# A change to a kernel

A Trainium2 kernel in Tile. Each change is traced through the code before it is run; then its result is given, and at the end why.

## The inputs

From the reference program:

~~~python
D_MODEL = 1024
BATCH = 1
SEQ = 256
DEPTH = 2
PLE_DIM = 256
D_FF = 2816
NORM_EPS = 1e-6
NEG_INF = -1e30
NUM_BUCKETS = 32
MAX_DISTANCE = 128
A_HEADS = 4
A_HEAD_DIM = 64
A_QBLOCK = 128
B_HEADS = 8
B_GROUPS = 2
B_REP = B_HEADS // B_GROUPS
B_HEAD_DIM = 64
B_CMP_LEN = 32
B_CMP_STRIDE = 16
B_CMP_HIDDEN = 256
B_SEL_BLOCK = 64
B_SEL_TOPK = 16
B_WINDOW = 512
B_QBLOCK = 64
B_SEL_FORCE = 1e6
C_HEADS = 8
C_GROUPS = 2
C_REP = C_HEADS // C_GROUPS
C_HEAD_DIM = 64
C_WINDOW = 128
C_QBLOCK = 128
A_WIDTH = A_HEADS * 2 * A_HEAD_DIM
B_WIDTH = B_HEADS * B_HEAD_DIM
B_KV = B_GROUPS * B_HEAD_DIM
C_WIDTH = C_HEADS * C_HEAD_DIM
C_KV = C_GROUPS * C_HEAD_DIM
N_BIAS_HEADS = A_HEADS + B_HEADS + C_HEADS
IN_SPLITS = (A_WIDTH, A_WIDTH, A_WIDTH,
             B_WIDTH, B_KV, B_KV, B_KV, B_KV, B_KV, B_KV, 3 * B_HEADS,
             C_WIDTH, C_KV, C_KV,
             D_MODEL, D_MODEL, D_MODEL)
kernel_name = "hybrid_diff_nsa_swa_macaron_trunk"
def setup_inputs(seed: int = 0) -> dict:
    key = jax.random.key(seed)
    ks = jax.random.split(key, 20)
    def nrm(k, shape, scale):
        return jax.random.normal(k, shape, jnp.float32) * scale
    return {
        'x': nrm(ks[0], (BATCH, SEQ, D_MODEL), 1.0),
        'p': nrm(ks[1], (DEPTH, BATCH, SEQ, PLE_DIM), 1.0),
        'norm_g': 1.0 + nrm(ks[2], (DEPTH, 4, D_MODEL), 0.05),
        'ffn1_wi': nrm(ks[3], (DEPTH, D_MODEL, 2 * D_FF), D_MODEL ** -0.5),
        'ffn1_wo': nrm(ks[4], (DEPTH, D_FF, D_MODEL), D_FF ** -0.5),
        'w_in': nrm(ks[5], (DEPTH, D_MODEL, D_IN), D_MODEL ** -0.5),
        'diff_lambda': nrm(ks[6], (DEPTH, 4, A_HEAD_DIM), 0.1),
        'diff_subln': 1.0 + nrm(ks[7], (DEPTH, 2 * A_HEAD_DIM), 0.05),
        'nsa_cmp_pos': nrm(ks[8], (DEPTH, 2, B_CMP_LEN, B_HEAD_DIM), 0.1),
        'nsa_cmp_w1': nrm(ks[9], (DEPTH, 2, B_CMP_LEN * B_HEAD_DIM, B_CMP_HIDDEN), (B_CMP_LEN * B_HEAD_DIM) ** -0.5),
        'nsa_cmp_w2': nrm(ks[10], (DEPTH, 2, B_CMP_HIDDEN, B_HEAD_DIM), B_CMP_HIDDEN ** -0.5),
        'swa_sinks': nrm(ks[11], (DEPTH, C_HEADS), 0.5),
        'w_branch': nrm(ks[12], (DEPTH, 3, A_WIDTH, D_MODEL), A_WIDTH ** -0.5),
        'w_out': nrm(ks[13], (DEPTH, D_MODEL, D_MODEL), D_MODEL ** -0.5),
        'ffn2_wi': nrm(ks[14], (DEPTH, D_MODEL, 2 * D_FF), D_MODEL ** -0.5),
        'ffn2_wo': nrm(ks[15], (DEPTH, D_FF, D_MODEL), D_FF ** -0.5),
        'w_ple': nrm(ks[16], (DEPTH, PLE_DIM, D_MODEL), PLE_DIM ** -0.5),
        'w_ple_gate': nrm(ks[17], (DEPTH, D_MODEL, D_MODEL), D_MODEL ** -0.5),
        'rel_bias': nrm(ks[18], (NUM_BUCKETS, N_BIAS_HEADS), 0.5),
        'final_norm': 1.0 + nrm(ks[19], (D_MODEL,), 0.05),
    }
def setup_inputs(seed=0):
    import zlib
    import numpy as np
    out = dict(_drawn_inputs(seed))
    spreads = {}
    factors = {'nsa_cmp_pos': 3.125, 'swa_sinks': 6.608}
    for name, (base, spread) in spreads.items():
        noise = np.random.default_rng([zlib.crc32(name.encode()), seed]).standard_normal(out[name].shape)
        drawn = base * np.exp(spread * noise) if base else spread * noise
        out[name] = jnp.asarray(drawn.astype(out[name].dtype))
    for name, factor in factors.items():
        out[name] = (out[name] * factor).astype(out[name].dtype)
    return out
~~~

## The kernel

This version passes the check below. Parts that the changes do not touch are left out, as marked.

~~~python
import math
from contextlib import ExitStack
import numpy as np
import concourse.bass as bass
import concourse.tile as tile
from concourse import mybir
from concourse._compat import with_exitstack
F32 = mybir.dt.float32
F32R = mybir.dt.float32r
U16 = mybir.dt.uint16
AF = mybir.ActivationFunctionType
ALU = mybir.AluOpType
AX = mybir.AxisListType
D, SEQ, DEPTH = 1024, 256, 2
# ... lines 15 to 17 left out
NT = SEQ // 128
NK = D // 128
NF = DFF // 128
FG = DFF // 256
BUCKETS, MAXDIST = 32, 128
NB = 20
REV = 384
SUB = 1024
SKEW = 8
AHEAD = 2
RAWS = 4
WBUFS = 6
FIRST, LAST = 7, 3
SPLIT = 16
# ... lines 32 to 48 left out
def _in_columns():
    sizes = [512, 512, 512, 512, 128, 128, 128, 128, 128, 128, 24, 512, 128, 128, 1024, 1024, 1024]
    names = "aq ak av bq bkc bvc bks bvs bkw bvw bg cq ck cv ga gb gc".split()
    at, pos = {}, 0
    for n, s in zip(names, sizes):
        at[n] = np.arange(pos, pos + s)
        pos += s
    gates = at["bg"].reshape(2, 2, 2, 3).transpose(3, 0, 2, 1).reshape(-1)
    cols = {
        "A0": np.concatenate([at["aq"][:256], at["ak"][:256]]),
        "A1": np.concatenate([at["aq"][256:], at["ak"][256:]]),
        "A2": at["av"],
        "Bk": np.concatenate([at["bkc"], at["bvc"], at["bks"], at["bkw"]]),
        "Bv": np.concatenate([at["bvs"], at["bvw"], gates]),
        "Bq": at["bq"],
        "Ck": np.concatenate([at["ck"], at["cv"]]),
        "Cq": at["cq"],
    }
    for b in "abc":
        for c in range(2):
            cols[f"g{b}{c}"] = at["g" + b][512 * c:512 * c + 512]
    return cols
def _subs(w, per):
    k, n = w.shape
    return w.reshape(k // (128 * per), per, 128, n).transpose(0, 2, 1, 3).reshape(-1, 128, per * n)
def _stream(i, x):
    cols = _in_columns()
    win = x["w_in"][i]
    def ffn(n, wi, wo):
        for f in range(FG):
            if f == FG - 1:
                w = np.concatenate([wi[:, 256 * f:256 * f + 256], wi[:, DFF + 256 * f:DFF + 256 * f + 256]], 1)
            else:
                o = DFF * (f % 2) + 256 * (f - f % 2)
                w = wi[:, o:o + 512]
            yield f"{n}{f}", _subs(w, 2)
        for c in range(2):
            yield f"{n}o{c}", _subs(wo[:, 512 * c:512 * c + 512], 2)
    def branch(b):
        for c in range(2):
            n = f"g{'abc'[b]}{c}"
            yield n, _subs(win[:, cols[n]], 2)
            yield f"br{b}{c}", _subs(x["w_branch"][i, b][:, 512 * c:512 * c + 512], 2)
# ... lines 92 to 98 stand in the diff
    for c in range(2):
        yield f"wo{c}", _subs(x["w_out"][i][:, 512 * c:512 * c + 512], 2)
    yield from ffn("F", x["ffn2_wi"][i], x["ffn2_wo"][i])
    for c in range(2):
        yield f"pp{c}", _subs(x["w_ple"][i][:, 512 * c:512 * c + 512], 2)
    for c in range(2):
        yield f"pg{c}", _subs(x["w_ple_gate"][i][:, 512 * c:512 * c + 512], 2)
def _layout(x):
    cols = _in_columns()
    xt = x["x"].reshape(NT, 128, NK, 128).transpose(0, 3, 2, 1).reshape(NT, 128, D)
    g = np.concatenate([x["norm_g"].reshape(DEPTH * 4, D), x["final_norm"].reshape(1, D)], 0)
    w2 = x["nsa_cmp_w2"].reshape(DEPTH, 2, 2, 128, 64).transpose(0, 3, 1, 2, 4)
    w2 = np.concatenate([w2[:, :, 0, :, None].repeat(2, 3).reshape(DEPTH, 128, 256),
                         w2[:, :, 1].reshape(DEPTH, 128, 128)], 2)
    pos = x["nsa_cmp_pos"].reshape(DEPTH, 2, 2, 8, 128).transpose(0, 4, 1, 2, 3).reshape(DEPTH, 128, 32)
    sinks = x["swa_sinks"].reshape(DEPTH, 2, 2, 2).transpose(0, 1, 3, 2).reshape(DEPTH, 8)
    return {
        "x": x["x"].reshape(SEQ, D),
        "xt": xt,
        "wbv": np.stack([x["w_in"][i][:, cols["Bv"]].reshape(NK, 128, 280).transpose(1, 0, 2).reshape(128, -1)
                         for i in range(DEPTH)]),
        "w2": w2,
        "pos": pos,
        "pT": x["p"].reshape(DEPTH, SEQ, 2, 128).transpose(0, 3, 2, 1).reshape(DEPTH, 128, 2 * SEQ),
        "ngt": g.reshape(-1, NK, 128).transpose(2, 0, 1).reshape(128, -1),
        "gfin": x["final_norm"].reshape(1, D),
        "lamp": x["diff_lambda"].reshape(DEPTH, 256),
        "subln": x["diff_subln"].T,
        "sinks": sinks,
        "relb": x["rel_bias"][:, _head_order()],
    }
def _constants():
    u = np.arange(REV)
    dist = u - 127
    n = np.maximum(dist, 0)
    nf = np.maximum(n, 1).astype(np.float32)
    big = 16 + (np.log(nf / np.float32(16)) / np.float32(math.log(MAXDIST / 16)) * np.float32(16)).astype(np.int32)
    bucket = np.where(n < 16, n, np.minimum(big, BUCKETS - 1))
    onehot = (bucket[None, :] == np.arange(BUCKETS)[:, None]).astype(np.float32)
    dead = np.zeros((NB, REV), np.float32)
    dead[:, dist < 0] = NEG
    dead[12:, dist >= 128] = NEG
    ql, t, m = np.arange(128)[:, None, None], np.arange(2)[None, :, None], np.arange(16)[None, None, :]
    cmask = ((128 * t + ql - 16 * m - 31 >= 0) & (m < 15)).astype(np.float32).reshape(128, 32)
# ... lines 143 to 149 stand in the diff
    host["lamp"] = np.broadcast_to(host["lamp"].reshape(1, -1), (128, 512))
    host["sinks"] = np.broadcast_to(host["sinks"].reshape(1, -1), (128, 8 * DEPTH))
    for name, parts in (("late", LATE), ("kept", KEPT)):
        rows = [host.pop(n) for n, _ in parts]
        host[name] = np.concatenate([np.concatenate([r, np.zeros((128 - len(r), r.shape[1]), np.float32)], 0) for r in rows], 1)
    return host
class Flow:
    def __init__(self):
        self.lanes = {}
    def start(self, side, pace, lane=0):
        self.lanes.setdefault(lane, [[], 0.0])[0].append((side, pace))
        return side
    def step(self, lane):
        if next(lane[0][0][0], self) is self:
            lane[0].pop(0)
    def tick(self):
        for lane in self.lanes.values():
            if lane[0]:
                lane[1] += lane[0][0][1]
                while lane[1] >= 1.0 and lane[0]:
                    lane[1] -= 1.0
                    self.step(lane)
    def join(self, side, ready=lambda: False):
        while not ready() and any(s is side for lane in self.lanes.values() for s, _ in lane[0]):
# ... lines 174 to 177 left out
def trunk(ctx: ExitStack, tc: tile.TileContext, a: dict, out: bass.AP, index: list):
    nc = tc.nc
    PS = bass.MemoryType.PSUM
    flow = Flow()
    base = ctx.enter_context(tc.tile_pool(name="base", bufs=1))
    psum = ctx.enter_context(tc.tile_pool(name="psum", bufs=1, space=PS))
    dram = ctx.enter_context(tc.tile_pool(name="dram", bufs=1, space=bass.MemoryType.DRAM))
    def bank(tag, bufs, name):
        return psum.tile([128, 512], F32, tag=tag, bufs=bufs, name=name)
    def mm_bank(name):
        return bank("mm", 2, name)
    wide = [True, 0]
    def product_bank(name):
        wide[1] += 1
        return bank("s" if wide[0] and wide[1] % 4 >= 2 else "mm", 2, name)
    def tp_bank(name):
        return bank("tp", 3, name)
    def y_bank(name):
        return bank("y", 1, name)
    def blk(name):
        return base.tile([128, 2, NK, 128], F32R, tag="blk", bufs=6, name=name)
    def stage(name="stage"):
        return base.tile([128, 512], F32, tag="stage", bufs=4, name=name)
    def sub(o, x, y):
        nc.vector.tensor_tensor(o, x, y, op=ALU.subtract)
    def split(hi, lo, src, scale=None):
        if scale is None:
            nc.scalar.activation(hi, src, AF.Copy)
            sub(lo, src, hi.bitcast(F32))
        else:
            nc.scalar.activation(hi, src, AF.Copy, scale=scale)
            nc.vector.scalar_tensor_tensor(lo, src, scale, hi.bitcast(F32), op0=ALU.mult, op1=ALU.subtract)
    def mul3(ps, xh, xl, wh, wl, start, stop, **kw):
        nc.tensor.matmul(ps, xh, wh, start=start, stop=False, **kw)
        nc.tensor.matmul(ps, xh, wl, start=False, stop=False, **kw)
        nc.tensor.matmul(ps, xl, wh, start=False, stop=stop, **kw)
    def transposes(ps, srcs):
        w = srcs[0].shape[-1]
# ... lines 216 to 222 stand in the diff
            self.tiles, self.at = [None] * len(pieces), [None] * len(pieces)
            if push:
                for j in range(len(pieces)):
                    self.push(j)
# ... lines 227 to 232 stand in the diff
            hi, lo = self.tiles[j]
            s = slice((k % self.per) * self.width, (k % self.per + 1) * self.width)
            return hi[:, s], lo[:, s]
    fetched, between = [0], []
    def fetch(n):
        while fetched[0] < min(n, len(queue)):
            queue[fetched[0]]()
            fetched[0] += 1
    class Seven:
        def __init__(self, i, src, count, then, x, y, held):
            self.i, self.src, self.count, self.then = i, src, count, then
            self.x, self.y, self.held = x, y, held
            self.raw, self.tiles, self.at = {}, {}, {}
            self.following = None
        def parts(self, area):
            return [area[:, SUB * j:SUB * j + SUB] for j in range(self.count)]
        def begin(self):
            f, first = self.src["12"]
            p, y = where[self.i, f][0] + first, self.y()
            self.held.dma_start(y.rearrange("p (j n) -> p j n", j=self.count),
                                a["wst"][p:p + self.count].rearrange("j p n -> p j n"))
            self.raw["12"] = self.parts(y)
        def push(self, n):
            self.at[n] = len(queue)
            queue.append(lambda: self.make(n))
        def fill(self, n):
            f, first = self.src[n]
            self.raw[n] = []
            for j in range(self.count):
                raw = base.tile([128, SUB], F32, tag="raw", bufs=RAWS, name="raw")
                nc.sync.dma_start(raw, a["wst"][where[self.i, f][0] + first + j])
                self.raw[n].append(raw)
# ... lines 265 to 269 left out
        def make(self, n):
# ... lines 271 to 275 left out
            self.tiles[n] = []
            for raw in self.raw[n]:
                hi = base.tile([128, SUB], F32R, tag="wh", bufs=WBUFS, name="wh")
                lo = base.tile([128, SUB], F32R, tag="wl", bufs=WBUFS, name="wl")
                split(hi, lo, raw)
                self.tiles[n].append((hi, lo))
            if n in self.then:
                self.minus(*self.then[n])
            if n == "t3" and self.following:
                self.following.begin()
        def __call__(self, n):
            fetch(self.at[n] + AHEAD + 1)
            return [(hi[:, o:o + 512], lo[:, o:o + 512]) for hi, lo in self.tiles[n] for o in (0, 512)]
    def load(src, n, parts=1, apart=False):
        raw = base.tile([128, SUB], F32, tag="raw", bufs=RAWS, name="raw")
        if apart:
            both = base.tile([128, 2, SUB], F32R, tag="blk", bufs=6, name="wb")
            hi, lo = both[:, 0], both[:, 1]
        else:
            hi = base.tile([128, SUB], F32R, tag="wh", bufs=WBUFS, name="wh")
            lo = base.tile([128, SUB], F32R, tag="wl", bufs=WBUFS, name="wl")
        for p in range(parts):
            s = slice(p * n // parts, (p + 1) * n // parts)
            nc.sync.dma_start(raw[:, s], src[:, s])
            split(hi[:, s], lo[:, s], raw[:, s])
# ... lines 301 to 306 stand in the diff
        pos += c
    def streamed(i, name, width, push=True, apart=()):
        p, c = where[i, name]
        return Weights(width, [(a["wst"][p + j], SUB) for j in range(c)], SUB // width, push, apart)
    def last_product(lhs, nk, done, name, w):
        def run():
            for t, s in ((0, slice(0, 512)), (1, slice(0, 256)), (1, slice(256, 512))):
                ps = mm_bank(f"{name}{t}")[:, s]
                for k in range(nk):
                    wh, wl = w(k)
                    xh, xl = lhs(t, k)
                    mul3(ps, xh, xl, wh[:, s], wl[:, s], k == 0, k == nk - 1)
                done(t, ps, s)
        return run
    def product(lhs, nk, done, name, w, skew=SKEW):
        def run():
            ps = [None] * NT
            for step in range(nk + skew):
                for t, k in ((0, step), (1, step - skew)):
                    if 0 <= k < nk:
                        wh, wl = w(k)
# ... lines 328 to 330 left out
                        mul3(ps[t][:, :w.width], xh, xl, wh, wl, k == 0, k == nk - 1)
# ... lines 332 to 334 left out
                        flow.tick()
        return run
    class Norm:
        def __init__(self, row):
            self.row = row
            self.stat = [stats[:, row, t, :] for t in range(NT)]
            self.T = [None] * NT
            self.kept = None
        def keep(self):
            self.kept = base.tile([128, NT, NK, 128], F32, tag="blk", bufs=6, name="xg")
        def turned(self, t, k, src, pin=False):
            if self.T[t] is None:
                self.T[t] = blk("nT")
            T, n = self.T[t], src.shape[-1] // 128
            g = ngt[:, self.row, k:k + n]
            if self.row % 2 == 0 and self.row < 4 * DEPTH:
                if self.kept is None:
                    self.keep()
                scaled = self.kept[:, t, k:k + n, :]
            else:
                scaled = stage("scaled")[:, :128 * n].rearrange("p (m q) -> p m q", q=128)
            ins = [nc.vector.tensor_tensor(scaled, src.rearrange("p (m q) -> p m q", q=128), g[:, :, None].to_broadcast([128, n, 128]), op=ALU.mult),
# ... lines 357 to 361 left out
        def turn_late(self, t):
# ... lines 363 to 369 left out
            flow.start(side(), 1.0, ("nt", t))
# ... lines 371 to 392 left out
    def residual(norm, c, scale, final=False):
        s = slice(512 * c, 512 * c + 512)
# ... lines 395 to 406 left out
    def residual_last(norm, scale):
        def done(t, x, s):
            o = slice(512 + s.start, 512 + s.stop)
            st = norm.stat[t]
            add = nc.vector.scalar_tensor_tensor(h[:, t, o], x, scale(t), h[:, t, o], op0=ALU.mult, op1=ALU.add)
            if put_off:
                tc.keep_in_program_order(add)
                put_off.pop()()
# ... lines 415 to 418 left out
            if s.stop < 512:
# ... lines 420 to 424 left out
                put_off.append(rest)
# ... lines 426 to 435 left out
    def finish(t, start, stop):
        if not last:
            last.append(base.tile([128, SUB], F32, tag="raw", bufs=RAWS, name="gfin"))
            nc.sync.dma_start(last[0], rows(a["gfin"], [[1, D]]))
            last.append(base.tile([128, NT, D], F32, tag="blk", bufs=6, name="hg"))
# ... lines 441 to 444 left out
    def finished(t, extra, r):
# ... lines 446 to 448 left out
        o = slice(512 + extra, 1024)
        nc.vector.scalar_tensor_tensor(y[1][:, extra:], h[:, t, o], r, gfin[:, o], op0=ALU.mult, op1=ALU.mult)
        if extra:
            nc.vector.tensor_scalar(y[1][:, :extra], hg[:, t, 512:512 + extra], r, None, op0=ALU.mult)
        for k, queue in enumerate((nc.scalar, nc.sync)):
            queue.dma_start(out[t * 128:(t + 1) * 128, 512 * k:512 * k + 512], y[k])
    def halves(x):
        return x.bitcast(U16).rearrange("p (n w) -> p n w", w=2)
    def turn_by_dma(pool, src, m):
# ... lines 458 to 460 left out
        nc.scalar.activation(cut.rearrange("p (w n) -> p w n", w=2), halves(src)[:, :128 * m].rearrange("p n w -> p w n"), AF.Copy)
        nc.sync.dma_start(flip, cut, transpose=True)
        def collect(late, whole=None):
            whole = stage("whole") if whole is None else whole
# ... lines 465 to 472 left out
    def ffn(i, n, norm, after, aside=None):
        pool = None
        gT, held, pending, now = [None] * NT, {}, [[] for _ in range(NT)], [0]
        sums, spare, whole4 = {}, [], []
# ... lines 477 to 482 left out
        def collect(t, upto=0):
            for entry in [e for e in pending[t] if e[1] <= upto or e[0] <= now[0]]:
                pending[t].remove(entry)
                _, first, m, whole = entry
                kept = None
                if first == SPLIT:
                    if not whole4:
                        whole4.append(base.tile([128, NT, 4, 128], F32, tag="blk", bufs=6, name="gw"))
                    kept = whole4[0][:, t].rearrange("p k q -> p (k q)")
# ... lines 492 to 508 left out
        def combine():
            xs = norm.kept
            both = [blk("xs") for _ in range(2)]
# ... lines 512 to 527 left out
        def area(m):
            def get():
                while len(spare) <= m:
                    spare.append(base.tile([128, 2 * SUB], F32, tag="blk", bufs=6, name="xy"[len(spare)]))
# ... lines 532 to 609 left out
        def lines():
# ... lines 611 to 618 left out
            def weights(fb, fa):
                src = {f"{r + 1}{c + 1}": (f"{n}{f}", 2 * r) for r in range(2) for c, f in enumerate((fa, fb))}
# ... lines 621 to 626 left out
            at, line, w = [0, 0], [None] * 2, [None] * 2
# ... lines 628 to 641 left out
        def outer():
# ... lines 643 to 645 left out
            def half(m):
                def get():
                    if not area:
                        area.append(base.tile([128, 2, SUB], F32, tag="blk", bufs=6, name="xy"))
                    return area[0][:, m]
                return get
            src = {f"{r + 1}{c + 1}": (f"{n}o{c}", SPLIT // 2 + r) for r in range(2) for c in range(2)}
# ... lines 653 to 688 left out
            def extra(name):
# ... lines 690 to 765 left out
    def attention(i, norm, after):
# ... lines 767 to 775 left out
        def heads(name):
            return blk(name).rearrange("p x (k t) q -> p x k (t q)", k=4)
        def toT(dst, t, blocks, srcs):
# ... lines 779 to 781 left out
            ts = slice(t * 128, (t + 1) * 128)
            split(dst[:, 0, blocks, ts], dst[:, 1, blocks, ts], v)
        turning = []
        def late_T(name, dst, t, n, sb):
            if name not in TURNS:
                return toT(dst, t, slice(0, n), [sb[:, 128 * k:128 * k + 128] for k in range(n)])
            collect = turn_by_dma(pool, sb, n)
            def side():
                for _ in range(QWAIT):
                    yield
                ts = slice(t * 128, (t + 1) * 128)
                split(dst[:, 0, :n, ts], dst[:, 1, :n, ts], collect(name in ON_DVE))
                yield
            turning.append(flow.start(side(), 1.0, ("qt", name, t)))
        def turned_all():
            while turning:
                flow.join(turning.pop(0))
        def scores(name, q, qb, t, key):
            ps = [psum.tile([128, 2, 256], F32, tag="s", bufs=2, name=name) for _ in range(2)]
            for m in range(2):
                for x, y in ((0, 0), (0, 1), (1, 0)):
                    for par in range(2):
                        r = slice(64 * par, 64 * par + 64)
# ... lines 805 to 813 left out
        def softmax(p, ps, bias, sink=None):
            n = len(ps)
            st = pool.tile([128, 32], F32, tag="st", bufs=4, name="st")
            for j in range(n):
                low = 3.0e38 if sink is None else sink[:, j:j + 1]
# ... lines 819 to 824 left out
        def turned(blocks):
# ... lines 826 to 829 left out
            split(T[:, 0, :n], T[:, 1, :n], ps[:, :n * 128].rearrange("p (j q) -> p j q", q=128))
            return T
        def pipelined(units, first, second):
            last = None
            for u in list(units) + [None]:
                if u is not None:
                    state = yield from first(u)
                if last is not None:
                    yield from second(*last)
                last = None if u is None else (u, state)
# ... lines 840 to 855 left out
        def done_av(t, ps):
            if t == 0:
                va[0] = blk("va").rearrange("p x (t k) e -> p x t (k e)", t=2)
            split(va[0][:, 0, t], va[0][:, 1, t], ps, norm.r(t))
        def attend_a():
# ... lines 861 to 879 left out
            def second(u, p):
# ... lines 881 to 884 left out
                for x in range(2):
                    o, hd = slice(x * 128, x * 128 + 128), slice((2 * m + x) * 128, (2 * m + x + 1) * 128)
# ... lines 887 to 891 left out
                for x in range(2):
                    o = slice(x * 128, x * 128 + 128)
# ... lines 894 to 903 left out
                split(yA[t][:, 0, 2 * m:2 * m + 2], yA[t][:, 1, 2 * m:2 * m + 2],
                      ps[:, :256].rearrange("p (k q) -> p k q", k=2), sg[:, i:i + 1])
                yield
            yield from pipelined([(m, t) for m in range(2) for t in range(NT)], first, second)
        kB, qB, vB, half, sig = [None], [None], [None], [None], [None] * NT
        def done_bk(t, ps):
# ... lines 910 to 912 left out
            for c in range(2):
                sb = stage()
                src = ps[:, 256 * c:256 * c + 256].rearrange("p (x d) -> p x d", d=64)
                dst = sb.rearrange("p (x u d) -> p x u d", u=2, d=64)
                nc.scalar.activation(dst[:, :, 0, :], src, AF.Copy, scale=norm.r(t))
                nc.vector.tensor_copy(dst[:, :, 1, :], dst[:, :, 0, :])
                srcs = [sb[:, k * 128:(k + 1) * 128] for k in range(4)]
                if c == 0:
                    c_ps = tp_bank("ct")
                    transposes(c_ps, srcs)
                    v = c_ps.rearrange("p (x m u) -> p x m u", x=4, u=2)
                    for par in range(2):
                        r = slice(64 * par, 64 * par + 64)
# ... lines 926 to 928 left out
        def values(v, ps, scale):
            o = v.rearrange("p g (x d) -> p g x d", x=2)
            split(o[:, :, 0], o[:, :, 1], ps.rearrange("p (g d) -> p g d", d=64), scale)
# ... lines 932 to 936 left out
            sig[t] = pool.tile([128, 24], F32, name=f"sig{t}")
            nc.scalar.activation(sig[t], ps[:, 256:280], AF.Tanh, scale=norm.half(t))
            nc.vector.tensor_scalar(sig[t], sig[t], 0.5, 0.5, op0=ALU.mult, op1=ALU.add)
        def done_q(dst, name):
            def done(t, ps):
                if t == 0:
                    dst[0] = heads(name)
                sb = stage()
                nc.scalar.activation(sb, ps, AF.Copy, scale=norm.eighth(t))
                late_T(name, dst[0], t, 4, sb)
            return done
        w1 = w2 = None
        def second_weights():
            nonlocal w2
            raw = base.tile([128, SUB], F32, tag="raw", bufs=RAWS, name="w2raw")
            nc.sync.dma_start(raw[:, :384], a["w2"][i])
# ... lines 953 to 962 stand in the diff
                    nc.vector.tensor_tensor(
# ... lines 964 to 988 stand in the diff
            nc.vector.tensor_scalar(gl, gl, 0.044715, 1.0, op0=ALU.mult, op1=ALU.add)
            nc.vector.tensor_tensor(gl, gl, g_ps, op=ALU.mult)
            yield
            nc.scalar.activation(gl, gl, AF.Tanh, scale=math.sqrt(2.0 / math.pi))
            nc.vector.tensor_scalar(gl, gl, 0.5, 0.5, op0=ALU.mult, op1=ALU.add)
            nc.vector.tensor_tensor(gl, gl, g_ps, op=ALU.mult)
            yield
            hid = pool.tile([128, 2, 128], F32R, name="hid")
            split(hid[:, 0], hid[:, 1], gl)
            yield
            yield
            w2h, w2l = w2[:, 0], w2[:, 1]
            k_ps = tp_bank("kc")
            for f in range(2):
                s, n = slice(128 * f, 128 * f + 128), slice(32 * f, 32 * f + 32)
                mul3(k_ps[:, :32], w2h[:, s], w2l[:, s], hid[:, 0, n], hid[:, 1, n], f == 0, f == 1)
            kbd = pool.tile([128, 2, 32], F32, name="kbd")
# ... lines 1006 to 1010 left out
            split(kt[:, 0], kt[:, 1], kbd)
            yield
            v_ps = tp_bank("vc")
            rows_ = base.tile([128, 2, 2, 128], F32R, tag="stage", bufs=4, name="rows")
# ... lines 1015 to 1020 left out
            for f in range(2):
                s = slice(256 + 64 * f, 320 + 64 * f)
# ... lines 1023 to 1028 left out
            for t in range(NT):
                yield from attend_cmp(t)
# ... lines 1031 to 1033 left out
        def gather(y, y_ps, g):
# ... lines 1035 to 1037 left out
            for par in range(2):
                r = slice(64 * par, 64 * par + 64)
                nc.vector.tensor_tensor(tmp[r], tmp[r], y_ps[r, 256 * par:256 * par + 256], op=ALU.add)
            v = tmp.rearrange("p (m q) -> p m q", m=2)
            split(y[:, 0, 2 * g:2 * g + 2, :], y[:, 1, 2 * g:2 * g + 2, :], v)
        yB, pcT, readyB = [None] * NT, {}, [0] * NT
        def attend_cmp(t):
# ... lines 1045 to 1062 left out
            nc.vector.tensor_tensor(p, p, cmask[:, None, t, :].to_broadcast([128, 8, 16]), op=ALU.mult)
# ... lines 1064 to 1069 left out
        def own(t, g):
            o = stage("own").rearrange("p (j q) -> p j q", j=4)
            nc.vector.tensor_tensor(o, pcT[t][:, None, :].to_broadcast([128, 4, 128]),
                                    hmask[:, 4 * g:4 * g + 4, None].to_broadcast([128, 4, 128]), op=ALU.mult)
            T = pool.tile([128, 2, 4, 128], F32R, tag="pT", bufs=3, name="pcT")
            split(T[:, 0], T[:, 1], o)
            return T
        def attend_b():
# ... lines 1078 to 1112 left out
            def second(u, p):
                g, t, ss = u
                if yB[t] is None:
                    yB[t] = y_tile("yB")
                if ss[0] == 0:
                    y_ps[g, t] = bank("s", 2, "yb") if g == t == 1 else y_bank("yb")
# ... lines 1119 to 1125 left out
                if ss[-1] == 1:
                    while t not in pcT:
# ... lines 1128 to 1135 left out
            yield from pipelined([(g, t, ss) for t, sets in ((0, [(0, 1)]), (1, [(0,), (1,)])) for g in range(2) for ss in sets], first, second)
        kC, qC, vC, yC = [None], [None], [None], [None] * NT
        def done_ck(t, ps):
# ... lines 1139 to 1142 left out
            src = ps[:, :128].rearrange("p (x d) -> p x d", d=64)
            dst = sb[:, :256].rearrange("p (x u d) -> p x u d", u=2, d=64)
            nc.scalar.activation(dst[:, :, 0, :], src, AF.Copy, scale=norm.r(t))
# ... lines 1146 to 1148 left out
        def attend_c():
# ... lines 1150 to 1152 left out
            def first(u):
# ... lines 1154 to 1160 left out
                sink = nsink[:, i, 4 * g:4 * g + 4]
# ... lines 1162 to 1184 left out
            yield from pipelined([(g, t) for g in range(2) for t in range(NT)], first, second)
        def branch(b, yT, side, last=False):
            def parts(c):
                th = [None] * NT
                s = slice(512 * c, 512 * c + 512)
# ... lines 1190 to 1192 left out
                def mix(t, ps):
# ... lines 1194 to 1198 left out
                    if last:
                        if c == 0:
                            mT[t] = blk("mT")
                        ps = tp_bank("mt")
                        transposes(ps, [merged[t][:, 512 * c + 128 * k:512 * c + 128 * k + 128] for k in range(4)])
                        split(mT[t][:, 0, 4 * c:4 * c + 4, :], mT[t][:, 1, 4 * c:4 * c + 4, :],
                              ps.rearrange("p (k q) -> p k q", k=4), 0.5)
                return gate, mix
            def gated(c, done):
                return product(norm.lhs, NK, done, "gate", streamed(i, f"g{'abc'[b]}{c}", 512))
            def mixed(c, done):
                return product(lambda t, k: (yT[t][:, 0, k, :], yT[t][:, 1, k, :]), 4, done, "br", streamed(i, f"br{b}{c}", 512), 4)
            both = [parts(c) for c in range(2)]
            if last:
                yield gated(0, both[0][0])
                wg = streamed(i, f"g{'abc'[b]}1", 512)
                gate_ps = [None] * NT
                def gates(t, ks):
                    for k in ks:
# ... lines 1218 to 1220 left out
                        flow.tick()
                    if ks[-1] == NK - 1:
                        with tc.high_priority(offset=150):
                            both[1][0](t, gate_ps[t])
                yield lambda: gates(0, range(NK))
                yield lambda: gates(1, range(NK - LEFT))
                ws = [streamed(i, f"br{b}{c}", 512) for c in range(2)]
                def tile(t):
                    for c in range(2):
                        ps = bank("mm" if t == 0 or c else "s", 2, f"br{t}")
                        for k in range(4):
                            wh, wl = ws[c](k)
                            mul3(ps, yT[t][:, 0, k, :], yT[t][:, 1, k, :], wh, wl, k == 0, k == 3)
                            flow.tick()
                        with tc.high_priority(offset=150):
                            both[c][1](t, ps)
                yield lambda: flow.join(sides[side], lambda: readyB[0] == 2)
                yield lambda: tile(0)
                yield lambda: flow.join(sides[side])
                yield lambda: gates(1, range(NK - LEFT, NK))
                yield lambda: tile(1)
            else:
                for c in range(2):
                    yield gated(c, both[c][0])
                    if c == 0:
                        yield lambda: flow.join(sides[side])
                    yield mixed(c, both[c][1])
        mT = [None] * NT
        def project(name, done, width=512):
            return product(norm.lhs, NK, done, name, streamed(i, name, width))
        yield begin
        yield project("A0", done_a(0))
        yield project("A1", done_a(1))
        yield project("A2", done_av)
        sides = {}
        def start(name, side, pace, lane=0):
            sides[name] = flow.start(side, pace, lane)
        yield turned_all
        yield lambda: start("a", attend_a(), PACE_A)
        yield project("Ck", done_ck, 256)
        yield project("Cq", done_q(qC, "qC"))
# ... lines 1262 to 1278 stand in the diff
        done = [after(c) for c in range(2)]
        ws = [streamed(i, f"wo{c}", 512, apart=APART[c]) for c in range(2)]
        def out():
            ps = {}
            for c, t, ks in ((0, 0, range(NK)), (1, 0, range(2)), (0, 1, range(NK)), (1, 0, range(2, NK)), (1, 1, range(NK))):
                for k in ks:
                    if k == 0:
                        ps[c, t] = product_bank(f"wo{t}")
                    mul3(ps[c, t], mT[t][:, 0, k, :], mT[t][:, 1, k, :], *ws[c](k), k == 0, k == NK - 1)
                    flow.tick()
                if ks[-1] == NK - 1:
                    with tc.high_priority(offset=150):
                        done[c](t, ps[c, t])
        yield out
    def ple(i, norm, after):
        pT = pp = None
        def begin():
            nonlocal pT, pp
            raw = base.tile([128, SUB], F32, tag="raw", bufs=RAWS, name="praw")
            nc.sync.dma_start(raw[:, :2 * SEQ], a["pT"][i])
            pT = base.tile([128, 2, 2, SEQ], F32R, tag="blk", bufs=6, name="pT")
            split(pT[:, 0], pT[:, 1], raw[:, :2 * SEQ].rearrange("p (k q) -> p k q", k=2))
            pp = base.tile([128, NT, D], F32, tag="blk", bufs=6, name="pp")
        def plain(s):
            return lambda t, ps: nc.scalar.activation(pp[:, t, s], ps, AF.Copy)
        def gate(s, add):
            def done(t, ps, o=slice(0, 512)):
                th = stage("th")[:, o]
                p = slice(s.start + o.start, s.start + o.stop)
# ... lines 1308 to 1314 left out
        last_layer = i == DEPTH - 1
        yield begin
        for c in range(2):
            yield product(lambda t, k: (pT[:, 0, k, t * 128:(t + 1) * 128], pT[:, 1, k, t * 128:(t + 1) * 128]), 2,
                          plain(slice(512 * c, 512 * c + 512)), "pp", streamed(i, f"pp{c}", 512), 2)
        for c in range(2):
            make = last_product if c and last_layer else product
            yield make(norm.lhs, NK, gate(slice(512 * c, 512 * c + 512), after(c)), "pg", streamed(i, f"pg{c}", 512))
    ngt = base.tile([128, 4 * DEPTH + 1, NK], F32, name="ngt")
    stats = base.tile([128, 4 * DEPTH + 1, NT, 8], F32, name="stats")
    h = base.tile([128, NT, D], F32, name="h")
    ident = base.tile([128, 128], F32, name="ident")
    small = base.tile([128, 8], F32, name="small")
    mhalf, nlam, sg = small[:, :4], small[:, 4:4 + DEPTH], small[:, 4 + DEPTH:4 + 2 * DEPTH]
    kept = base.tile([128, sum(n for _, n in KEPT)], F32, name="kept")
    def columns(x, parts):
        at = 0
        for _, n in parts:
# ... lines 1333 to 1339 stand in the diff
    def rows(src, steps):
        return bass.AP(tensor=src.tensor, offset=src.offset, ap=[[0, 128]] + steps)
    def read_band(b, first, queue=nc.sync):
        ap = table[:, :]
        queue.dma_start(b, bass.AP(tensor=ap.tensor, offset=ap.offset + first * REV, ap=[[1, 128], [REV, 4], [1, 256]]))
    def back(b, n, step=1):
        return bass.AP(tensor=b.tensor, offset=b.offset + step * (n - 1), ap=list(b.ap)[:-1] + [[-step, n]])
    def fetched_late(queue, *args):
        tc.keep_in_program_order(queue.dma_start(*args))
    def setup(pool):
        late = pool.tile([128, sum(n for _, n in LATE)], F32, name="late")
        fetched_late(nc.sync, late, a["late"])
        fetched_late(nc.sync, kept, a["kept"])
        lamp, subln, onehot, dead, relb = columns(late, LATE)
        lamp = lamp.rearrange("p (l n) -> p l n", l=DEPTH)
        onehot, dead, relb = onehot[:32], dead[:NB], relb[:32]
        yield
        tb_ps = mm_bank("tb")
        nc.tensor.matmul(tb_ps[:NB, :REV], relb, onehot, start=True, stop=True)
        tb = dead
        nc.vector.tensor_tensor(tb, tb_ps[:NB, :REV], dead, op=ALU.add)
        nc.gpsimd.dma_start(table[0, :].rearrange("(n u) -> n u", n=NB), tb)
        nc.gpsimd.memset(cbias, NEG)
        nc.vector.tensor_scalar(nsink, nsink, -1.0, None, op0=ALU.mult)
# ... lines 1364 to 1369 left out
        for i in range(DEPTH):
# ... lines 1371 to 1376 left out
        for g in range(2):
            b = pool.tile([128, 4, 256], F32, tag="band", bufs=2, name="band")
            read_band(b, 4 + 4 * g, nc.gpsimd)
            bands.append(b.rearrange("p (par pr) c -> p par pr c", par=2))
# ... lines 1381 to 1388 left out
    def phase(name):
        while opened:
            opened.pop().close()
        stack = ExitStack()
        opened.append(stack)
        current[:] = [stack.enter_context(tc.tile_pool(name=name, bufs=1, reuse_waits="tile"))]
        return current[0]
    norms = [Norm(n) for n in range(4 * DEPTH + 1)]
    work = []
    for i in range(DEPTH):
# ... lines 1399 to 1402 left out
        work += ple(i, n[3], lambda c, n=n, i=i: residual_last(n[4], lambda t: 0.5) if c and i == DEPTH - 1
                    else residual(n[4], c, lambda t: 0.5, i == DEPTH - 1))
    nc.scalar.dma_start(ngt, a["ngt"].rearrange("p (n k) -> p n k", k=NK))
    nc.vector.memset(mhalf, -0.5)
    idle = base.tile([128, 512], F32R, tag="stage", bufs=4, name="idle")
    nc.vector.memset(idle.bitcast(F32), 0.0)
    nc.scalar.activation(nlam, mhalf[:, :DEPTH], AF.Silu)
# ... lines 1410 to 1413 left out
    xt = base.tile([128, NT, D], F32, tag="blk", bufs=6, name="xt")
    def opening(t, k):
        nc.sync.dma_start(xt[:, t, 128 * k:128 * k + 512], a["xt"][t][:, 128 * k:128 * k + 512])
        rest = k
        if k == t == 0:
            norms[0].turned(t, k, xt[:, t, 128 * k:128 * k + 128])
            rest += 1
            between.append(lambda: norms[0].turned(t, rest, xt[:, t, 128 * rest:128 * k + 512], True))
# ... lines 1422 to 1424 left out
    fetch(1)
    opening(1, 0)
    fetch(2)
    opening(0, 4)
    fetch(3)
    opening(1, 4)
    fetch(4)
    def tokens_in():
        for t in range(NT):
            nc.sync.dma_start(h[:, t, :], a["x"][t * 128:(t + 1) * 128, :])
        nc.sync.dma_start(ident, a["ident"])
# ... lines 1436 to 1441 left out
    while opened:
        opened.pop().close()
def kernel(**inputs):
    import concourse.bacc as bacc
    from concourse.bass_utils import run_bass_kernel_spmd
    x = {k: np.asarray(v) for k, v in inputs.items()}
    stream = [(i, n, s) for i in range(DEPTH) for n, s in _stream(i, x)]
    index = [(i, n, len(s)) for i, n, s in stream]
    host = {**_layout(x), "wst": np.concatenate([s for _, _, s in stream], 0), **_constants()}
    host = {n: np.ascontiguousarray(v) for n, v in _packed(host).items()}
    nc = bacc.Bacc("TRN2", target_bir_lowering=False, num_devices=1)
    arrays, aps = {}, {}
    for n, v in host.items():
        arrays[f"in_{n}"] = v
        aps[n] = nc.dram_tensor(f"in_{n}", v.shape, mybir.dt.from_np(v.dtype), kind="ExternalInput").ap()
# ... lines 1457 to 1460 left out
    return r.results[0]["out_y"].reshape(1, SEQ, D)
~~~

## The check

Each version is built for the chip and then run in the instruction-level simulator with its race detector on. The run must end, and the outputs must be finite and agree with the reference within bounds. A version can fail by a data race, a semaphore race, a deadlock, NaN or inf, wrong values, a read of memory that it has not written, or a refusal by the build. The simulator fills memory that was never written with NaN and refuses most reads of bytes that still belong to an earlier tile. Tile gives a tile its slot at its first write; tiles of one tag take their slots in the order in which the code first writes them, while other ready work may be reordered; a deadlock over slots is found when the kernel is built.

## Change 1, to the kernel above

~~~diff
--- before.py
+++ after.py
@@ -92,7 +92,7 @@
     yield from ffn("f", x["ffn1_wi"][i], x["ffn1_wo"][i])
     for n in ("A0", "A1", "A2", "Ck", "Cq", "Bk", "Bq"):
         yield n, _subs(win[:, cols[n]], SUB // len(cols[n]))
-    yield "w1", np.concatenate([_subs(x["nsa_cmp_w1"][i, kv], 4) for kv in range(2)], 0)
+    yield "w1", _subs(x["nsa_cmp_w1"][i].reshape(2, 16, 128, 256).transpose(1, 0, 2, 3).reshape(-1, 256), 4)
     yield from branch(0)
     yield from branch(2)
     yield from branch(1)
@@ -143,7 +143,7 @@
     own = np.arange(8)[:, None] == np.array([4 * g + 2 * pr + par for g in range(2) for par in range(2) for pr in range(2)])
     hmask = own.repeat(16, 0).astype(np.float32)
     return {"onehot": onehot, "dead": dead, "cmask": cmask, "hmask": hmask, "ident": np.eye(128, dtype=np.float32),
-            "fold": np.tile(np.eye(32, dtype=np.float32), (2, 1))}
+            "fold": np.tile(np.eye(32, dtype=np.float32), (4, 1))}
 LATE = [("lamp", 512), ("subln", DEPTH), ("onehot", REV), ("dead", REV), ("relb", NB)]
 KEPT = [("cmask", 32), ("hmask", 8), ("fold", 32), ("sinks", 8 * DEPTH)]
 def _packed(host):
@@ -216,7 +216,7 @@
         for k, s in enumerate(srcs):
             p = s.shape[0]
             nc.tensor.transpose(ps[:w, k * p:(k + 1) * p], s, ident[:p, :p])
-    queue = []
+    queue, extra = [], []
     class Weights:
         def __init__(self, width, pieces, per, push=True, apart=()):
             self.width, self.per, self.pieces, self.apart = width, per, pieces, apart
@@ -227,6 +227,8 @@
         def push(self, j):
             self.at[j] = len(queue)
             queue.append(lambda: self.tiles.__setitem__(j, load(*self.pieces[j], 2 if self.at[j] < 2 else 1, j in self.apart)))
+            if extra and j % 1 == 0:
+                extra.pop(0)()
         def __call__(self, k):
             j = k // self.per
             fetch(self.at[j] + AHEAD + 1)
@@ -301,6 +303,23 @@
             if between:
                 between.pop()()
         return hi, lo
+    class Whole:
+        def __init__(self, i, name):
+            p, c = where[i, name]
+            self.src = [a["wst"][p + j] for j in range(c)]
+            self.tiles, self.at = [None] * c, [None] * c
+            extra.extend(lambda j=j: self.push(j) for j in range(c))
+        def push(self, j):
+            self.at[j] = len(queue)
+            queue.append(lambda: self.load(j))
+        def load(self, j):
+            self.tiles[j] = base.tile([128, SUB], F32, tag=("wh", "wl")[j % 2], bufs=WBUFS, name="w1")
+            nc.sync.dma_start(self.tiles[j], self.src[j])
+        def ready(self, j, lag):
+            return self.at[j] is not None and fetched[0] >= self.at[j] + lag
+        def __call__(self, j):
+            fetch(self.at[j] + 1)
+            return self.tiles[j]
     where, pos = {}, 0
     for i, n, c in index:
         where[i, n] = (pos, c)
@@ -953,10 +972,11 @@
             w2 = pool.tile([128, 2, 384], F32R, name="w2")
             split(w2[:, 0], w2[:, 1], raw[:, :384])
         kc, vc, c_sb = [None], [None], [None]
-        def compress():
+        def compressing():
             pos = pool.tile([128, 2, 2, 8], F32, name="pos")
             nc.sync.dma_start(pos, a["pos"][i].rearrange("p (v s j) -> p v s j", v=2, s=2))
-            e = pool.tile([128, 2, 2, 8, 32], F32, tag="p", bufs=3, name="e")
+            e = base.tile([128, 2, 2, 8, 32], F32, tag="blk", bufs=6, name="e")
+            yield
             nc.vector.memset(e[:, :, 1, :, 31:32], 0.0)
             for kv in range(2):
                 for s in range(2):
@@ -964,25 +984,26 @@
                         e[:, kv, s, :, 0:32 - s],
                         half[0][:, 2 * kv:2 * kv + 2, :].rearrange("p g (n j) -> p j (g n)", j=8)[:, :, s:],
                         pos[:, kv, s, :, None].to_broadcast([128, 8, 32 - s]), op=ALU.add)
-            es = base.tile([128, 2, 2, 8, 2, 32], F32R, tag="blk", bufs=6, name="es")
-            ev = es.rearrange("p a b c x n -> p (a b c) x n")
-            split(ev[:, :, 0], ev[:, :, 1], e.rearrange("p a b c n -> p (a b c) n"))
-            c_ps = mm_bank("cmp")
-            for kv in range(2):
-                for k in range(16):
-                    both = es[:, kv, k // 8, k % 8].rearrange("p x n -> p (x n)")
-                    wh, wl = w1(16 * kv + k)
-                    o = c_ps[:64, kv * 256:(kv + 1) * 256]
-                    nc.tensor.matmul(o, both, wh, start=k == 0, stop=False)
-                    nc.tensor.matmul(o, both, wl, start=False, stop=k == 15)
-                    flow.tick()
-            c_sb[0] = pool.tile([128, 512], F32, name="c_sb")
-            nc.vector.tensor_copy(c_sb[0][:64], c_ps[:64])
+                yield
+            c_ps = bank("tp", 3, "cmp")
+            for j in range(8):
+                while not w1.ready(j, 3):
+                    yield
+                w = w1(j)
+                for x in range(4):
+                    k, kv = 2 * j + x // 2, x % 2
+                    q = 32 * (2 * kv + k % 2)
+                    nc.tensor.matmul(c_ps[q:q + 32, :256], e[:, kv, k // 8, k % 8], w[:, 256 * x:256 * x + 256], start=j == 0, stop=j == 7)
+                yield
+            c_sb[0] = pool.tile([128, 256], F32, name="c_sb")
+            nc.vector.tensor_copy(c_sb[0], c_ps[:, :256])
         def compressed():
+            yield from compressing()
             yield
             g_ps = tp_bank("gl")[:, :128]
-            for k in range(4):
-                nc.tensor.matmul(g_ps[:, 32 * k:32 * k + 32], c_sb[0][:64, 128 * k:128 * k + 128], fold, start=True, stop=True)
+            for k in (0, 2, 1, 3):
+                r = slice(64 * (k // 2), 64 * (k // 2) + 64)
+                nc.tensor.matmul(g_ps[:, 32 * k:32 * k + 32], c_sb[0][r, 128 * (k % 2):128 * (k % 2) + 128], fold[r], start=True, stop=True)
             yield
             gl = pool.tile([128, 128], F32, name="gl")
             nc.scalar.activation(gl, g_ps, AF.Square)
@@ -1262,17 +1283,16 @@
         yield project("Bk", done_bk)
         yield turned_all
         yield lambda: start("c", attend_c(), PACE_C)
+        w1 = Whole(i, "w1")
+        yield second_weights
+        yield lambda: start("compressed", compressed(), 1.0, 1)
         wbv = a["wbv"][i]
         yield product(norm.lhs, NK, done_bv, "Bv",
                       Weights(280, [(wbv[:, k * 280:(k + n) * 280], n * 280) for k, n in ((0, 3), (3, 3), (6, 2))], 3))
         yield project("Bq", done_q(qB, "qB"))
         yield from branch(0, yA, "a")
-        yield second_weights
         yield turned_all
         yield lambda: start("b", attend_b(), PACE_B)
-        w1 = streamed(i, "w1", 256)
-        yield compress
-        yield lambda: start("compressed", compressed(), 1.0, 1)
         yield from branch(2, yC, "c")
         yield from branch(1, yB, "b", True)
         yield lambda: wide.__setitem__(slice(0, 2), [True, -1])
@@ -1333,7 +1353,7 @@
             yield x[:, at:at + n]
             at += n
     cmask, hmask, fold, nsink = columns(kept, KEPT)
-    cmask, fold = cmask.rearrange("p (t n) -> p t n", t=2), fold[:64]
+    cmask = cmask.rearrange("p (t n) -> p t n", t=2)
     nsink = nsink.rearrange("p (d n) -> p d n", d=DEPTH)
     cbias = base.tile([128, NT, 8, 16], F32, name="cbias")
     table = dram.tile([1, NB * REV], F32, name="table")
~~~

### Trace

1. The hunks, in order.
- H1: the `w1` stream is reordered to rows (k, kv, 128), still `_subs(…, 4)`.
- H2: `fold` grows from 64 to 128 rows.
- H3 and H4: a list `extra`; each `Weights.push` pops one entry.
- H5: class `Whole` loads F32 `[128, SUB]` tiles by DMA into tags `wh`/`wl` (6 slots each), unsplit.
- H6: `compress` becomes the generator `compressing`; `e` moves from `pool` tag `p` to `base` tag `blk`.
- H7: `es` and its split go; `c_ps` moves from tag `mm` to `tp`; plain F32 matmuls write four 32-partition strips; `c_sb` becomes `[128, 256]`; the fold matmuls read `c_sb[r]` and `fold[r]`.
- H8: `w1`, `second_weights` and the start of `compressed` move ahead of `Bv`.
- H9: `fold` keeps all 128 partitions.

2. Layout of `w1`. The array is 4096 × 256 and `per` is 4, so 4096/512 = 8 pieces of 1024 columns, matching `SUB` and `range(8)`. Piece j, column block x is row block 4j+x = 2k+kv, so k = 2j + x//2 and kv = x%2, as the code has it. j=0 gives (k,kv) = (0,0), (0,1), (1,0), (1,1); j=7 ends at (15,1). The indices agree.

3. The compression matmuls. `q = 32 * (2 * kv + k % 2)` gives 0, 64, 32, 96 for x = 0..3, on every j. The stationary operand `e[:, kv, k // 8, k % 8]` is 128 × 32 and the output is 32 × 256 fp32, half a bank. Does a later `start=j == 0` clear an earlier group's bits? The Trainium skill, "PSUM — Partial Sum Buffer", states that the first matmul of a group clears bits over the bank only in the quadrants it writes, and that different column tiles may use one bank together. The four groups own four quadrants, and the outputs start at 0/32/64/96, so they stay independent. Both operands are F32 in SBUF.

4. Writers before readers. `e[:, kv, s, :, 0:32 - s]` covers all of s=0 and columns 0..30 of s=1; the memset fills column 31. `half[0]` comes from `done_bk`, and `Bk` still precedes the start. `c_ps[:, :256]` is written on all 128 partitions before the copy into `c_sb`. `fold` occupies 32 columns of `kept` as before, now with 128 real rows.

5. The `extra` list. `list(...)` order in `work +=` runs the generator while building: `Whole` adds 8 entries; `Bv` pushes 3 pieces, `Bq` 4, and `ga0` pops the eighth. The queue reads Bv0, w1_0, Bv1, w1_1, Bv2, w1_2, Bq0, w1_3 … Bq3, w1_6, ga0_0, w1_7. `extra` is empty before layer 1. The nested `def extra(name)` in `ffn` is local to that function and does not shadow the name seen by `Weights.push`. `ready(j, 3)` needs `fetched` ≥ at+3, so `fetch(self.at[j] + 1)` loads nothing new.

6. Slots in `wh`/`wl`. With Bv0 at position p, w1_0 is at p+1 and is ready at fetched ≥ p+4. Using Bv1 (p+2) fetches to p+5. So a `w1` tile is consumed about one main piece after its load, once three opening ticks have passed; `Bv` gives 16 ticks. Each tag holds the current piece, one or two pieces ahead and at most two `w1` tiles: up to 5 of 6. The main stream does not stall on these.

7. Slots in `tp` and `blk`. `c_ps` holds one of 3 `tp` banks from j=0 to the copy after j=7, that is through `Bq` and into `ga0`. Other `tp` tiles, such as those from `turned` in `attend_c` and `toT`, are short-lived and share the other two. `e` takes 2·2·8·32·4 = 4096 bytes, under the 8 KiB `blk` slot, and is held over the same stretch, while `es` no longer takes a slot later. The count of live `blk` tiles there (among them norm `T`, `qC`, `qB`, `kB`) depends on lines that are left out; no cycle follows from the printed lines. Tag `p` loses a user.

8. The fold matmuls, values. k=0 reads `c_sb[0:64, 0:128]`, k=2 reads `c_sb[64:128, 0:128]`, k=1 reads `c_sb[0:64, 128:256]`, k=3 reads `c_sb[64:128, 128:256]`. Partitions 0..63 hold kv=0 (even and odd k), 64..127 hold kv=1; `fold[r]` adds the two 32-row halves. Block k is kv = k//2, hidden half k%2, as the old `128 * k` slicing gave. Both operands start on the same partition. The arithmetic is right.

9. The fold matmuls, bank. All four write `g_ps = tp_bank("gl")[:, :128]`, one bank, columns 0..31, 64..95, 32..63, 96..127 in issue order, each over 128 partitions, so over all four quadrants. Their operands have 64 rows, starting at partitions 0, 64, 0, 64. The row position of a matmul follows its operands' start partition, so consecutive matmuls are on different row tiles. Before the change all four read `[:64]`, one row tile. Is anything between them? The loop holds the four matmuls alone, with no `yield` and no other engine's instruction; their columns are disjoint, so no data dependency joins them, and Tile gives two TensorE instructions on one tile queue order only. The Trainium skill, "TensorE: Matmul & The Clock Gate", states that matmuls start and end in program order but that those on different row groups run concurrently, a few nanoseconds apart. The Trainium skill, "PSUM — Partial Sum Buffer", states that different row tiles may not access one bank at the same time, and that such writes to one bank × quadrant raise the collision error from 4 fp32 columns upward; here each writes 32. The pair k=0, k=2 is therefore an unordered pair of writes into one bank. For comparison, `scores` alternates `r = slice(64 * par, …)` beside two separate PSUM tiles `ps`, though its deciding lines are left out.

10. Remaining moves. `second_weights` only runs earlier; `w2` is written before `compressed` reads it. `attend_cmp` now may be reached earlier and reads `qB`. The j=7 step needs fetched ≥ at(w1_7)+3, reached during `ga0`, while `turned_all` comes only after `branch(0)`. Whether `qB` is split late depends on `TURNS`, which is left out; if it is, the split is delayed `QWAIT` ticks. `compressed` has over ten yields first and lines 1028 to 1062 are partly left out, so an early read is possible but not shown.

11. Weighing. The bank conflict of step 9 is present on every schedule, first in layer 0 at the k=0, k=2 pair. A slot deadlock (step 7) or an early `qB` read (step 10) is only possible and rests on unprinted lines. The forecast is a PSUM bank conflict reported as a data race.

Verdict before the run: it fails with a data race (chance of passing: 22 in 100).

### Result

The version failed with a data race.

~~~text
PsumBankConflict: PSUM bank conflict (core 0): PE WRITE(gl_2900) and the earlier PE WRITE(gl_2900) both use PSUM bank 2, partitions 0-31, and nothing orders them: the earlier instruction is PE instruction #1413 and engine PE is only synchronized with PE instructions through #1406. PSUM collision: two Tensor Engine matmuls from different row tiles (stationary operands at SBUF partitions 0 and 64, tiling mode 64x128) write the same PSUM bank quadrant (partitions 0-127 and 0-127) without ordering. The PE array runs different row tiles of one tiling mode concurrently; on trn2 this is NRT error 1004 (PSUM_COLLISION) at 4 or more fp32 columns per matmul and silently wrong sums at 1-2 columns.
Prior Instruction I-2901 :  PE Matmult wait:S[DVE_49]>=363 out=[dt.float32@gl_2900_set:[[512, 128], [1, 32]]] in=[dt.float32@kept_68_set+40:[[88, 64], [1, 32]], dt.float32@c_sb_2881_set:[[256, 64], [1, 128]]] start_tensor_calc=True stop_tensor_calc=True tile_size=(64, 128) tile_position=(0, 0) 
Current Instruction I-2902 :  PE Matmult out=[dt.float32@gl_2900_set+64:[[512, 128], [1, 32]]] in=[dt.float32@kept_68_set+5672:[[88, 64], [1, 32]], dt.float32@c_sb_2881_set+16384:[[256, 64], [1, 128]]] start_tensor_calc=True stop_tensor_calc=True tile_size=(64, 128) tile_position=(64, 0) 
~~~

## Trying a fix

Step 9 found it: I-2901 (k=0, tile_position (0, 0)) and I-2902 (k=2, tile_position (64, 0)) write `gl_2900` in bank 2 with queue order only. All writers of `g_ps` need one row tile; full-height `c_sb` against `ident` columns supplies that without another bank or tile.

~~~diff
--- before.py
+++ after.py
@@ -1002,7 +1002,8 @@
             yield
             g_ps = tp_bank("gl")[:, :128]
-            for k in (0, 2, 1, 3):
-                r = slice(64 * (k // 2), 64 * (k // 2) + 64)
-                nc.tensor.matmul(g_ps[:, 32 * k:32 * k + 32], c_sb[0][r, 128 * (k % 2):128 * (k % 2) + 128], fold[r], start=True, stop=True)
+            for k in range(4):
+                for x in range(2):
+                    q = 64 * (k // 2) + 32 * x
+                    nc.tensor.matmul(g_ps[:, 32 * k:32 * k + 32], c_sb[0][:, 128 * (k % 2):128 * (k % 2) + 128], ident[:, q:q + 32], start=x == 0, stop=x == 1)
             yield
             gl = pool.tile([128, 128], F32, name="gl")
~~~

Eight matmuls now contract all 128 partitions, so every write of `g_ps` comes from one row tile. Columns `q` to `q+31` of `ident` select one strip, and x=0,1 add the even and odd strips of one kv. Groups are consecutive and on disjoint columns, so clearing bits is harmless. No memory is added and the build already passed. The remaining risk is a hidden early read of `qB`, whose timing rests on left-out lines. Chance of passing: 80 in 100.

The patched version passed the check.

The run confirms that the two row tiles on `g_ps` were the only fault the check met; the patched version was not run on a chip. It cures the fault: every fold matmul contracts all 128 partitions. One row tile for all writers of `g_ps` is not the only cure, as the text before the run has it: a PSUM tile of its own for each row tile would also keep them apart. It keeps the early start and the unsplit `Whole` tiles, but issues eight fold matmuls where four stood. In the printed lines `fold` is now unused, so its 128 rows could be dropped.

## Why change 1 failed

The message states the rule that step 9 applied, for row tiles of one tiling mode: they run concurrently and may not write one bank quadrant unordered. The earlier kernel was safe because all four matmuls read `c_sb[0][:64, …]`, a single row tile.

A chip would be harmed: each matmul writes 32 fp32 columns, and error 1004 appears from 4 upward (not run).

The trace in hindsight. Step 9 decided it. Step 6's slot count is false, though the failure does not rest on it: with `SKEW = 8` and `NK` 8, `product` reads every piece for t=0 before t=1 starts, so in `Bq` the four `Bq` pieces, the prefetched first piece of `ga0` and `w1_6` take all six `wh` slots, not five.

The build succeeded, which settles step 7's doubt about a slot deadlock. The patched version keeps the early start of `compressed`, so step 10's early `qB` read does not arise there in the simulator. It also keeps the strip layout of step 3 and sums the same strips as step 8, and its values passed; the matmuls of step 8 as written were not checked for values. Layer 0 in step 11 is likely; the message names no layer.

Left-out lines carried step 5 (how `attention` enters `work`), step 7 (the other `tp` and `blk` users), step 10, and the `scores` aside in step 9.

To carry over. When a change makes consecutive matmuls take operands from different start partitions, such as 0 and 64, check whether their outputs share a PSUM bank and quadrant. Disjoint columns and TensorE queue order do not separate different row tiles of one tiling mode that write one bank quadrant.
